# A change to a kernel

A Trainium2 kernel in raw Bass. Each change is traced through the code before it is run; then its result is given, and at the end why.

## The inputs

From the reference program:

~~~python
D_MODEL = 1024
BATCH = 1
SEQ = 128
DEPTH = 2
DEC_BATCH = 1
DEC_SEQ = 256
PAST_LEN = 128
GRID_W = 64
Q_BLOCK = 128
ROPE_BASE = 10000.0
NORM_EPS = 1e-6
DIFF_HEADS = 4
DIFF_QK_DIM = 32
DIFF_V_DIM = 2 * DIFF_QK_DIM
MLA_HEADS = 4
MLA_Q_RANK = 256
MLA_KV_RANK = 128
MLA_NOPE_DIM = 64
MLA_ROPE_DIM = 32
MLA_V_DIM = 64
GQA_HEADS = 8
GQA_KV_HEADS = 2
GQA_HEAD_DIM = 64
GQA_GROUP = GQA_HEADS // GQA_KV_HEADS
MIX_WIDTH = DIFF_HEADS * DIFF_V_DIM + MLA_HEADS * MLA_V_DIM + GQA_HEADS * GQA_HEAD_DIM
IN_SIZES = (DIFF_HEADS * 2 * DIFF_QK_DIM, DIFF_HEADS * 2 * DIFF_QK_DIM, DIFF_HEADS * DIFF_V_DIM,
            MLA_Q_RANK, MLA_KV_RANK, MLA_ROPE_DIM,
            GQA_HEADS * GQA_HEAD_DIM, GQA_KV_HEADS * GQA_HEAD_DIM, GQA_KV_HEADS * GQA_HEAD_DIM)
PEER_HEADS = 8
PEER_N_KEYS = 128
PEER_N_EXPERTS = PEER_N_KEYS * PEER_N_KEYS
PEER_KEY_DIM = 256
PEER_TOPK = 16
PEER_BLOCK = 128
kernel_name = "hybrid_diffusion_peer_trunk_step"
~~~

The reference program's inputs, by name, type and shape:

~~~text
x_prompt: float32 [1, 128, 1024]
x_sample: float32 [1, 256, 1024]
c: float32 [1, 1024]
cache_diff_k: float32 [1, 2, 128, 4, 2, 32]
cache_diff_v: float32 [1, 2, 128, 4, 64]
cache_mla_ckv: float32 [1, 2, 128, 128]
cache_mla_krope: float32 [1, 2, 128, 32]
cache_gqa_k: float32 [1, 2, 128, 2, 64]
cache_gqa_v: float32 [1, 2, 128, 2, 64]
c_ctx: float32 [1024]
w_mod: float32 [2, 1024, 6144]
b_mod: float32 [2, 6144]
w_in: float32 [2, 1024, 1952]
diff_lambda: float32 [2, 4, 32]
diff_subln_g: float32 [2, 64]
mla_q_norm_g: float32 [2, 256]
mla_kv_norm_g: float32 [2, 128]
mla_w_uq: float32 [2, 256, 384]
mla_w_ukv: float32 [2, 128, 512]
gqa_q_norm_g: float32 [2, 64]
gqa_k_norm_g: float32 [2, 64]
w_out: float32 [2, 1024, 1024]
ln1_g: float32 [2, 1024]
ln1_b: float32 [2, 1024]
ln2_g: float32 [2, 1024]
ln2_b: float32 [2, 1024]
peer_wq: float32 [2, 1024, 2048]
peer_keys: float32 [2, 8, 2, 128, 128]
peer_u: float32 [2, 16384, 1024]
peer_v: float32 [2, 16384, 1024]
~~~

## The kernel

This version passes the check below. Parts that the changes do not touch are left out, as marked.

~~~python
import math
from contextlib import ExitStack
import concourse.bass as bass
from concourse import mybir
F32 = mybir.dt.float32
I32 = mybir.dt.int32
U32 = mybir.dt.uint32
ALU = mybir.AluOpType
ACT = mybir.ActivationFunctionType
X = mybir.AxisListType.X
P = 128
D = 1024
KT = D // P
L = 2
PAST = 128
GRID_W = 64
EPS = 1e-6
ALPHA = (2 * L) ** 0.25
N_EXP = 128 * 128
TOPK = 16
R_HEADS = 8
SLOTS = R_HEADS * TOPK
AQ, AK, AV, CQ, CKV, KR, GQ, GK, GV, WIN = 0, 256, 512, 768, 1024, 1152, 1184, 1696, 1824, 1952
CA_K, CA_V, CA_CKV, CA_KR, CA_GK, CA_GV, CA_N = 0, 256, 512, 640, 672, 800, 928
G_Q, G_K, G_SUB, G_KV, G_CQ, G_N = 0, 64, 128, 192, 320, 576
WT = 2048 + 256
IN_T = 8
IN_C = WIN // IN_T
OUT_T = 4
WQ_T = 8
MOD_T = 4
UQ_N = 384
UKV_N = 512
MATS = 20
SCALE = [32 ** -0.5] * 8 + [96 ** -0.5] * 4 + [64 ** -0.5] * 8
RING = 15
WRING = 3
HALF = SLOTS // 2
STRIP = 512
GELU_C = (2 / math.pi) ** 0.5
RROWS = 2
BLOCKS = {"P": (0,), "S": (1, 2)}
KEYS = {"P": 1, "S": 3}
KV = 3840
AREA = KV + 3968
def lambda_init(l):
    return 0.8 - 0.6 * math.exp(-0.3 * l)
COST = {"mod": 2.8, "ln1": (5.5, 2.8), "h_t": 2.5, "win": 6.8, "prep": (1.2, 7, 2.6, 3), "k_t": 2, "q_t": 4, "q_rope": 1.5,
        "qm_t": 1, "cache_t": 2, "kv_mla": 5, "heads": 2, "mix": 1, "wout": 3.6, "ln_x": (2.5, 5.2, 2.5),
        "ln_h": (5.2, 2.5), "route": 1.5, "topk": 4.7, "pick": (4.4, 6.5, 4.4, 6.5), "fin": (1.3, 6.5, 2.5), "idx_t": 1}
def cost_of(x):
    c = COST[x[0]]
    return c[x[4]] if type(c) is tuple else c
PREP_PIECES = {"P": 2, "S": 4}
HEAD_TURNS = 3
WIN_ORDER = (3, 4, 5, 6, 7, 0, 1, 2)
def ln1_steps(l, s, b):
    return [("ln1", l, s, b, 0), ("ln1", l, s, b, 1), ("h_t", l, s, b, 0)]
def win_steps(l, s):
    out = []
    for n in WIN_ORDER:
        out.append(("win", l, s, n, 0))
        if n == 4:
            out += [("prep", l, s, b, 0) for b in BLOCKS[s]]
        if n == 7:
            out += [("prep", l, s, b, i) for b in BLOCKS[s] for i in range(1, max(PREP_PIECES[s] - 1, 2))]
    if s == "S":
        out += [("prep", l, s, b, 3) for b in BLOCKS[s]]
    return out
def key_steps(l, s):
    out = [("k_t", l, s, b, 0) for b in BLOCKS[s]]
    if s == "S":
        out += [("cache_t", l, s, 0, 0)]
    return out + [("kv_mla", l, s, 0, 0)]
def block_steps(l, s, b):
    out = [("q_t", l, s, b, 0), ("q_rope", l, s, b, 0), ("qm_t", l, s, b, 0)]
    out += [("heads", l, s, b, i) for i in range(MATS + HEAD_TURNS)]
    out += [("mix", l, s, b, 0), ("h_t", l, s, b, 1)]
    out += [("wout", l, s, b, n) for n in range(OUT_T)]
    out += [("ln_x", l, s, b, i) for i in range(3)] + [("ln_h", l, s, b, i) for i in range(2)] + [("h_t", l, s, b, 2)]
    for n in range(WQ_T + 1):
        out += [("route", l, s, b, n)]
        if n >= 2:
            out += [("topk", l, s, b, n - 2)]
        if n - 2 == R_HEADS // 2 - 1:
            out += [("pick", l, s, b, i) for i in (0, 1)]
    return out + [("topk", l, s, b, R_HEADS - 1)] + [("pick", l, s, b, i) for i in (2, 3)] + [("idx_t", l, s, b, 0)]
def mod_steps(l, rows_=range(6)):
    return [("mod", l, "", row, c) for row in rows_ for c in range(MOD_T)]
def fill(steps, fillers, after):
    out, todo, due = [], list(fillers), 0
    for x in steps:
        out.append(x)
        due += after.get(x[0], 0)
        out += todo[:int(due)]
        todo, due = todo[int(due):], due % 1
    return out + todo
def weave(l, b, during_u, during_v):
    out = []
    cost, done = sum(cost_of(x) for x in during_u), 0
    u = 0
    def u_to(n):
        nonlocal u
        while u < n:
            at = min(n, u // HALF * HALF + HALF)
            out.append(("u", l, "", b, (u, at - u)))
            u = at
            if u % HALF == 0:
                out.append(("gelu", l, "", b, u // HALF - 1))
    for x in during_u:
        out.append(x)
        done += cost_of(x)
        u_to(int(SLOTS * done / cost))
    u_to(SLOTS)
    cost, done = sum(cost_of(x) for x in during_v), 0
    v = 0
    def v_to(n):
        nonlocal v
        while v < n:
            at = min(n, v // HALF * HALF + HALF)
            if v == HALF:
                out.append(("wdiag", l, "", b, 1))
            out.append(("v", l, "", b, (v, at - v)))
            v = at
    for x in during_v:
        out.append(x)
        done += cost_of(x)
        v_to(int(HALF // 2 * done / cost) * 4)
    v_to(SLOTS)
    return out + [("fin", l, "", b, 0)]
def fin_rest(l, b):
    return [("fin", l, "", b, i) for i in (1, 2)]
def early_mod(x):
    return x[0] == "mod" and x[1] == 0 and x[3] < 5
def plan():
    p, s1, s2 = ln1_steps(0, "P", 0), ln1_steps(0, "S", 1), ln1_steps(0, "S", 2)
    win = win_steps(0, "P")
    first = mod_steps(0, (1,))
    steps = [("cond", 0, "", 0, 0)] + first[:2] + p[:1] + first[2:] + mod_steps(0, (0,)) + p[1:]
    steps += win[:1] + s1[:1] + win[1:2] + s1[1:2] + win[2:5] + s1[2:] + s2[:1] + win[5:6] + s2[1:2] + win[6:9] + s2[2:] + win[9:]
    prompt = key_steps(0, "P") + block_steps(0, "P", 0)
    cut = prompt.index(("pick", 0, "P", 0, 1)) + 1
    steps += fill(prompt[:cut], mod_steps(0, (2, 3, 4)), {"k_t": 1, "q_t": 1, "heads": 0.45})
    def to_mix(l, s, b):
        own = block_steps(l, s, b)
        at = own.index(("wout", l, s, b, 0))
        return own[:at], own[at:]
    sample = win_steps(0, "S")
    turned = [x for x in sample if x[0] == "prep" and x[4] > 1]
    steps += weave(0, 0, prompt[cut:] + mod_steps(0, (5,)) + [x for x in sample if x not in turned],
                   turned + key_steps(0, "S") + block_steps(0, "S", 1))
    early, late = to_mix(0, "S", 2)
    steps += weave(0, 1, fin_rest(0, 0) + early, late + mod_steps(1, (0, 1)))
    steps += weave(0, 2, fin_rest(0, 1) + fill(ln1_steps(1, "P", 0) + win_steps(1, "P"), mod_steps(1, (2, 3)), {"win": 1}),
                   fill(key_steps(1, "P") + block_steps(1, "P", 0), mod_steps(1, (4, 5)),
                        {"k_t": 1, "q_t": 1, "mix": 1, "wout": 1, "ln_x": 1}))
    steps += weave(1, 0, fin_rest(0, 2) + ln1_steps(1, "S", 1) + ln1_steps(1, "S", 2) + win_steps(1, "S"),
                   key_steps(1, "S") + block_steps(1, "S", 1))
    early, late = to_mix(1, "S", 2)
    steps += weave(1, 1, fin_rest(1, 0) + early, late)
    steps += weave(1, 2, fin_rest(1, 1), []) + fin_rest(1, 2)
    return steps
def rows_wanted(x):
    kind, l, s, b, e = x
    st = {"P": 0, "S": 1}.get(s, int(b > 0))
    if kind == "ln1" and b == 2:
        return ()
    return tuple(16 * l + (2 * r + st if r < 6 else 6 + r) for r in
                 {("ln1", 1): (1, 0), ("ln_x", 0): (2,), ("ln_x", 2): (6, 7), ("ln_h", 1): (4, 3),
                  ("fin", 0): (5,), ("fin", 2): (8, 9)}.get((kind, e), ()))
def with_rows(steps):
    def after(i, x):
        kind, l, s, b, e = x
        if kind == "fin":
            return i - 2 if e == 0 else steps.index((kind, l, s, b, 0))
        if kind == "ln1":
            return steps.index((kind, l, s, b, 0)) - 1
        return steps.index({0: ("wout", l, s, b, OUT_T - 2), 2: ("ln_x", l, s, b, 0)}[e] if kind == "ln_x" else
                           ("ln_x", l, s, b, 2))
# ... lines 180 to 189 left out
STEPS = with_rows(plan())
MODS = [x for x in STEPS if x[0] == "mod"]
EARLY = sum(early_mod(x) for x in MODS)
def route_banks(e, mm):
    return (mm + 1, mm) if e == 1 else (mm, mm + (e < WQ_T))
def banks_used(x):
    kind, l, s, i, e = x
    if early_mod(x):
        return 0, 0
    if kind == "heads":
        return int(e < MATS), int(2 <= e < MATS + 2)
    if kind == "route":
        return (e < WQ_T) + (e > 0), 0
    return {"idx_t": (0, 1), "gelu": (0, 1), "cond": (0, 1), "mod": (1, 0), "row": (2, 0), "h_t": (0, 2), "win": (1, 0), "k_t": (0, 2), "q_t": (1, 2), "qm_t": (0, 1),
            "cache_t": (0, 2), "kv_mla": (4 + KEYS.get(s, 0), 0), "wout": (1, 0)}.get(kind, (0, 0))
def walk():
    mm = t = slot = 0
    for x in STEPS:
        yield x, mm, t, slot
        a, b = banks_used(x)
        mm, t = mm + a, t + b
        if x[0] in "uv":
            slot += x[4][1]
GATHERS = [(x[0], (3 * x[1] + x[3]) * SLOTS + x[4][0] + i) for x in STEPS if x[0] in "uv" for i in range(x[4][1])]
def pair(i):
    return i // HALF * HALF + i % 4 * 16 + i % HALF // 4
def load_plan():
    at = list(enumerate(STEPS))
    tiles = []
    for i, (kind, l, s, b, e) in at:
# ... lines 220 to 222 left out
            tiles.append([("win", l, b), i, i])
# ... lines 224 to 228 left out
            tiles.append([("wout", l, e), i, i])
# ... lines 230 to 242 left out
def trunk_program(nc, t_in, t_out):
    with ExitStack() as ctx:
        def sb(name, shape, dt=F32):
            return ctx.enter_context(nc.sbuf_tensor(name, shape, dt))
        def ps(name, shape):
            return ctx.enter_context(nc.psum_tensor(name, shape, F32))
        def sem(name):
            return ctx.enter_context(nc.semaphore(name))
        expert = sb("expert", [P, RING, D])
# ... lines 252 to 254 left out
        hT = sb("hT", [P, KT, 3 * P])
# ... lines 256 to 260 left out
        ident = sb("ident", [P, P])
# ... lines 262 to 277 left out
        gate = sb("gate", [P, 2, SLOTS])
        eidx_t = sb("eidx_t", [P, 2, P], I32)
        dots = sb("dots", [P, SLOTS])
        acts = sb("acts", [P, 2, 2, HALF])
        acts_t = sb("acts_t", [P, P])
        gelu = sb("gelu", [P, 2, HALF])
        strip = sb("strip", [P, 4, STRIP])
        acc = ps("acc", [P, D])
        mmb = [ps(f"mmb{i}", [P, 512]) for i in range(2)]
        trb = [ps(f"trb{i}", [P, 512]) for i in range(2)]
        ob = [ps(f"ob{i}", [P, 512]) for i in range(2)]
        def cut(t, at, shape):
            n = int(math.prod(shape))
            v = t[:, at:at + n]
            if len(shape) == 2:
                v = v.rearrange("p (a b) -> p a b", b=shape[1])
            if len(shape) == 3:
                v = v.rearrange("p (a b c) -> p a b c", b=shape[1], c=shape[2])
            return v
        def proj(b):
            j = max(b - 1, 0)
            return wide[:, j * WIN:(j + 1) * WIN]
        def part(l, b):
            return (3 * l + b) % 2
        def views(first, last, *shapes):
            out, at = [], first
            for shape in shapes:
                out.append(cut(area, at, shape))
                at += int(math.prod(shape))
            assert at <= last, (at, last)
            return out
# ... lines 309 to 328 left out
        mod_added = sem("mod_added")
# ... lines 330 to 333 left out
        t_full = sem("t_full")
        t_free = sem("t_free")
# ... lines 336 to 338 left out
        o_free = sem("o_free")
# ... lines 340 to 352 left out
        h_placed = sem("h_placed")
        dot_ready = sem("dot_ready")
# ... lines 355 to 361 left out
        acc_read = sem("acc_read")
# ... lines 363 to 366 left out
        def counter():
            seen = {}
            def count(name, n=1):
                seen[name] = seen.get(name, 0) + n
                return seen[name]
            return count
# ... lines 373 to 417 left out
        def _(pool):
# ... lines 419 to 424 left out
            for (kind, l, s, b, e), mm, t, slot in walk():
# ... lines 426 to 430 left out
                for k in range(k0, k0 + n):
# ... lines 432 to 435 left out
                    if kind == "v" and k == 0:
                        pool.wait_ge(t_free, at_idx[l, b] + 1)
                    if g >= RING:
                        was, i = GATHERS[g - RING]
                        pool.wait_ge(dot_ready if was == "u" else slot_done, i + 1)
                    if kind == "u":
                        at = eidx[:, part(l, b), k:k + 1]
# ... lines 443 to 446 left out
        @block.tensor
        def _(pe):
            n = counter()
            tile = 0
            def mm_bank(u):
                if u >= 2:
                    pe.wait_ge(mm_free, u - 1)
                return mmb[u % 2]
            def t_bank(u):
                if u >= 2:
                    pe.wait_ge(t_free, u - 1)
                return trb[u % 2]
            def weights():
                nonlocal tile
                pe.wait_ge(w_in_slot[tile % WRING], 16 * (tile // WRING + 1))
                tile += 1
                return wt[:, (tile - 1) % WRING, :]
            for (kind, l, s, b, e), mm, t, slot in walk():
                B = BLOCKS.get(s, ())
                NB, KB = len(B), KEYS.get(s, 0)
                K = KB * P
                j = max(b - 1, 0)
                cols = slice(j * P, (j + 1) * P)
                if kind == "cond":
                    pe.wait_ge(cond_in, 32)
                    pe.wait_ge(cond_silu, 1)
                    pe.transpose(t_bank(t)[:, 0:16], cond_rows, ident[0:16, 0:16]).then_inc(t_full, 1)
                if kind == "mod":
                    k = n("mods") - 1
                    early = early_mod((kind, l, s, b, e))
                    if k == 0:
                        pe.wait_ge(t_free, 1)
                    if early and k >= 2:
                        pe.wait_ge(mod_added, k - 1)
                    bank = acc[:, k % 2 * 512:k % 2 * 512 + 256] if early else mm_bank(mm)
                    w = weights()
                    at = 30 - 16 * l - 2 * b
                    for kt in range(KT):
                        q = 32 * (kt % 4)
                        m = pe.matmul(bank[q:q + 32, 0:256], csp[:, kt, at:at + 32], w[:, kt * 256:(kt + 1) * 256],
                                      start=kt < 4, stop=kt >= 4, skip_group_check=True)
                    m.then_inc(mod_full if early else mm_full, 1)
                if kind == "row":
                    pe.wait_ge(mod_added, n("mods", 0))
                    for half in range(2):
                        pe.matmul(mm_bank(mm + half)[:], sel[:, e:e + 1].to_broadcast([P, P]),
# ... lines 493 to 502 left out
                if kind == "win":
                    if b == WIN_ORDER[0]:
                        pe.wait_ge(t_free, t)
                    bank = mm_bank(mm)
                    w = weights()
# ... lines 508 to 512 left out
                if kind == "wout":
                    if e == 0:
                        pe.wait_ge(t_free, t)
                    bank = mm_bank(mm)
                    w = weights()
# ... lines 518 to 521 left out
                if kind == "k_t":
                    pe.wait_ge(prep_done, n("prep"))
                    pe.wait_ge(mm_free, mm)
                    p = proj(b)
# ... lines 526 to 557 left out
                if kind == "cache_t":
# ... lines 559 to 563 left out
                    bank = t_bank(t + 1)
                    pe.transpose(bank[0:96, 0:P], cache[:, CA_KR - 64:CA_GK], ident[:]).then_inc(t_full, 1)
                if kind == "kv_mla":
                    pe.wait_ge(t_free, t)
                    ukv = weights()[:, 0:UKV_N].rearrange("p (h c) -> p h c", h=4)
                    for h in range(4):
# ... lines 570 to 576 left out
                if kind == "heads":
                    if e == 0:
                        pe.wait_ge(mm_free, mm)
                        pe.wait_ge(t_free, t)
                        at_mm, at_t = {}, {}
                    def scores(m, u):
# ... lines 583 to 594 left out
                    def turns(m, u):
                        bank = t_bank(u)
                        pe.wait_ge(mm_free, at_mm[m] + 1)
                        for kb in range(KB):
                            tr = pe.transpose(bank[:, kb * P:(kb + 1) * P], E[:, m % 2, kb * P:(kb + 1) * P], ident[:])
                        tr.then_inc(t_full, 1)
                        at_t[m] = u
                    def values(m, kb):
                        own = kb < NB
                        src = proj(B[kb]) if own else cache
                        if m < 8:
                            c = (AV if own else CA_V) + 64 * (m // 2)
                        elif m < 12:
                            return vm[:, kb, 64 * (m - 8):64 * (m - 7)]
                        else:
                            c = (GV if own else CA_GV) + 64 * ((m - 12) // 4)
                        return src[:, c:c + 64]
                    def outputs(m):
                        if m % 8 == 0:
                            use = n("obank") - 1
                            if use >= 2:
                                pe.wait_ge(o_free, use - 1)
                        obank = ob[(n("obank", 0) - 1) % 2]
                        pe.wait_ge(t_free, at_t[m] + 1)
                        for kb in range(KB):
                            o = pe.matmul(obank[:, (m % 8) * 64:(m % 8) * 64 + 64],
                                          ET[:, m % 2, kb * P:(kb + 1) * P], values(m, kb),
                                          start=kb == 0, stop=kb == KB - 1)
                        if m % 8 == 7 or m == MATS - 1:
                            o.then_inc(o_full, 1)
                    if e < MATS:
                        scores(e, mm)
                    if 2 <= e < MATS + 2:
                        turns(e - 2, t)
                    if e >= 3:
                        outputs(e - 3)
                if kind == "route":
                    if e == 0:
                        pe.wait_ge(t_free, t)
                        at_wq = {}
                    at_q, at_s = route_banks(e, mm)
                    def queries():
                        bank = mm_bank(at_q)
                        w = weights()
                        for i in range(2):
                            for kt in range(KT):
                                m = pe.matmul(bank[:, i * P:(i + 1) * P], w[:, kt * 256 + i * P:kt * 256 + (i + 1) * P],
                                              hT[:, kt, b * P:(b + 1) * P], start=kt == 0, stop=kt == KT - 1)
                        m.then_inc(mm_full, 1)
                        at_wq[e] = at_q, w
                    def scored():
                        use, w = at_wq[e - 1]
                        bank = mm_bank(at_s)
                        pe.wait_ge(mm_free, use + 1)
                        for i in range(2):
                            m = pe.matmul(bank[:, i * P:(i + 1) * P], qT[:, (e - 1) % 2, i, :],
                                          w[:, 2048 + i * P:2048 + (i + 1) * P], start=True, stop=True)
                        m.then_inc(mm_full, 1)
# ... lines 653 to 658 left out
                if kind == "idx_t":
                    pe.wait_ge(idx_ready, 2 * (3 * l + b + 1))
                    bank = t_bank(t)
                    for half in range(2):
                        m = pe.transpose(bank[:, half * P:(half + 1) * P], e1_twice[:, half * P:(half + 1) * P], ident[:])
                    m.then_inc(t_full, 1)
                if kind == "gelu":
                    pe.wait_ge(act_ready, 2 * (3 * l + b) + e + 1)
                    pe.transpose(t_bank(t)[:, 0:P], acts[:, e].rearrange("p i c -> p (i c)"), ident[:]).then_inc(t_full, 1)
                if kind == "u" and e[0] == 0:
                    if 3 * l + b > 0:
                        pe.wait_ge(acc_read, 3 * l + b)
                    for kt in range(KT):
                        pe.transpose(acc[:, kt * P:(kt + 1) * P], hT[:, kt, b * P:(b + 1) * P], ident[:]).then_inc(h_placed, 1)
                if kind == "v":
                    k0, cnt = e
                    for k in range(k0, k0 + cnt, 4):
                        g = slot + k - k0
                        h, c = k // HALF, k % HALF // 4
                        if k == 0:
                            pe.wait_ge(dot_ready, SLOTS * (3 * l + b + 1))
                        if k % HALF == 0:
                            pe.wait_ge(strip_ready, 2 * (3 * l + b) + h + 1)
                        at = 32 * c
                        for i, half in ((0, 0), (1, 0), (0, 1), (2, 0), (1, 1), (3, 0), (2, 1), (3, 1)):
                            cs = slice(half * 512, half * 512 + 512)
                            if half == 0:
                                pe.wait_ge(landed[(g + i) % RING], 16 * ((g + i) // RING + 1))
                            m = pe.matmul(acc[32 * i:32 * i + 32, cs], strip[:, i, at:at + 32],
                                          expert[:, (g + i) % RING, cs], start=k < 4, stop=False,
# ... lines 689 to 692 left out
        def _(act):
            n = counter()
            def link(ins):
                ins.then_inc(a_seq, 1)
                act.wait_ge(a_seq, n("a_seq"))
            def mm_copy(dst, src_of, u):
                act.wait_ge(mm_full, n("mm_full"))
                act.activation(dst, src_of(mmb[u % 2]), ACT.Copy).then_inc(mm_free, 1)
            def weigh(src):
                for q in range(2):
                    rows_ = slice(HALF * q, HALF * q + HALF)
                    act.activation(strip[rows_, :, q:STRIP:34],
                                   src[rows_, q:P:2].rearrange("p (i c) -> p i c", i=4), ACT.Copy).then_inc(strip_half, 1)
                act.wait_ge(strip_half, n("strip_half", 2))
                act.sem_inc(strip_ready, 1)
            def t_wait(u):
                act.wait_ge(t_full, n("t_full"))
                return trb[u % 2]
            act.wait_ge(cond_in, 32)
            act.activation(cond_e, cond_rows, ACT.Exp, scale=-1.0).then_inc(cond_exp, 1)
            for (kind, l, s, b, e), mm, t, slot in walk():
                B = BLOCKS.get(s, ())
                NB, KB = len(B), KEYS.get(s, 0)
                K = KB * P
                j = max(b - 1, 0)
                cols = slice(j * P, (j + 1) * P)
                if kind == "cond":
                    bank = t_wait(t)
                    act.wait_ge(mods_zero, 2)
                    act.activation(csp[:, :, 30:32], bank[:, 0:16].rearrange("p (s c) -> p c s", s=2), ACT.Copy
                                   ).then_inc(t_free, 1)
                if (kind, l, b, e) == ("h_t", 0, 1, 0):
                    act.wait_ge(lam_dots, 2 * L)
# ... lines 726 to 728 left out
                elif kind == "mod":
                    n("mm_full")
                    act.wait_ge(mod_added, n("mods"))
                    if mm > 0:
                        act.wait_ge(mm_free, mm)
# ... lines 734 to 740 left out
                if kind == "h_t":
                    for half in range(2):
                        bank = t_wait(t + half)
                        act.activation(hT[:, 4 * half:4 * half + 4, b * P:(b + 1) * P],
                                       bank[:].rearrange("p (a c) -> p a c", a=4), ACT.Copy).then_inc(t_free, 1)
                if kind == "win":
                    if b == WIN_ORDER[0] and s == "S":
# ... lines 748 to 752 left out
                if kind == "k_t":
                    bank = t_wait(t)
                    act.activation(kdT[:, :, cols], bank[:, 0:256].rearrange("p (a c) -> p a c", a=2), ACT.Copy)
                    act.activation(kgT[:, cols], bank[:, 256:384], ACT.Copy)
                    act.activation(ckvT[:, cols], bank[:, 384:512], ACT.Copy).then_inc(t_free, 1)
                    bank = t_wait(t + 1)
                    for h in range(4):
                        m = act.activation(kmT[64:96, h, cols], bank[64:96, 0:P], ACT.Copy)
                    m.then_inc(t_free, 1)
                if kind == "q_t":
                    routed = n("routed", 2) - 2
# ... lines 764 to 766 left out
                    act.activation(qdT, bank[:, 0:256].rearrange("p (a c) -> p a c", a=2), ACT.Copy, scale=SCALE[0])
                    act.activation(cqT, bank[:, 256:512].rearrange("p (a c) -> p a c", a=2), ACT.Copy).then_inc(t_free, 1)
                    bank = t_wait(t + 1)
                    act.activation(qgT, bank[:].rearrange("p (a c) -> p a c", a=4), ACT.Copy, scale=SCALE[-1]
                                   ).then_inc(t_free, 1)
                    mm_copy(qm, lambda bk: bk[:, 0:UQ_N], mm)
                if kind == "qm_t":
                    bank = t_wait(t)
                    act.activation(qmT[0:96], bank[0:96, :].rearrange("p (a c) -> p a c", a=4), ACT.Copy,
                                   scale=SCALE[8]).then_inc(t_free, 1)
                if kind == "cache_t":
                    kc = slice(2 * P, 3 * P)
# ... lines 779 to 792 left out
                    def turned(m, u):
                        bank = t_wait(u)
                        act.activation(ET[:, m % 2, 0:K], bank[:, 0:K], ACT.Copy).then_inc(t_free, 1)
# ... lines 796 to 817 left out
                    def scored():
                        head = n("head") - 1
                        if head >= 2:
                            act.wait_ge(topk_done, head - 1)
                        mm_copy(rs[:, (e - 1) % 2], lambda bk: bk[:, 0:256].rearrange("p (i c) -> p i c", i=2), at_s)
# ... lines 823 to 859 left out
        def _(v):
            n = counter()
            def link(ins):
                ins.then_inc(v_seq, 1)
                v.wait_ge(v_seq, n("v_seq"))
            def inv_sqrt(dst, src, scale):
                w = src.shape[-1]
                link(v.tensor_scalar(newton[:, 0:w], src, scale, EPS, ALU.mult, ALU.add))
                newton_steps(dst)
            def newton_steps(dst):
                w = dst.shape[-1]
                val, t = newton[:, 0:w], newton[:, 12:12 + w]
                link(v.tensor_scalar(t.bitcast(U32), val.bitcast(U32), 1, None, ALU.logical_shift_right))
                link(v.tensor_scalar(dst.bitcast(U32), t.bitcast(U32), -1.0, float(0x5F3759DF), ALU.mult, ALU.add))
                for _ in range(3):
                    link(v.tensor_tensor(t, dst, dst, ALU.mult))
                    link(v.scalar_tensor_tensor(out=t, in0=t, scalar=-0.5, in1=val, op0=ALU.mult, op1=ALU.mult))
                    link(v.scalar_tensor_tensor(out=dst, in0=t, scalar=1.5, in1=dst, op0=ALU.add, op1=ALU.mult))
            def normed(dst, src):
                for c in range(2):
                    link(v.bn_stats(small[:, 16 + 6 * c:22 + 6 * c], src[:, c * 512:(c + 1) * 512]))
                link(v.bn_aggr(small[:, 28:30], small[:, 16:28]))
                inv_sqrt(small[:, 30:31], small[:, 29:30], 1.0)
                link(v.tensor_scalar(dst, src, small[:, 28:29], small[:, 30:31], ALU.subtract, ALU.mult))
            def squares(p, c0, c1, dst):
                link(v.tensor_tensor_reduce(t1[:, 0:c1 - c0], p[:, c0:c1], p[:, c0:c1], 1.0, 0.0,
                                            ALU.mult, ALU.add, dst))
            def rms(p, c0, c1, g0, l, scale):
                link(v.scalar_tensor_tensor(out=p[:, c0:c1], in0=p[:, c0:c1], scalar=scale,
                                            in1=gain[:, l, g0:g0 + c1 - c0], op0=ALU.mult, op1=ALU.mult))
            def head_squares(p, heads):
                w = heads * 64
                link(v.tensor_tensor(t1[:, 0:w], p, p, ALU.mult))
                link(v.tensor_reduce(small[:, 34:34 + heads], t1[:, 0:w].rearrange("p (h d) -> p h d", d=64), X, ALU.add))
            def head_rms(p, heads, gains):
                p3 = p.rearrange("p (h d) -> p h d", d=64)
                link(v.tensor_tensor(p3, p3, small[:, 34:34 + heads].unsqueeze(2).to_broadcast([P, heads, 64]), ALU.mult))
                for h0, h1, g in gains:
                    link(v.tensor_tensor(p3[:, h0:h1], p3[:, h0:h1], g.unsqueeze(1).to_broadcast([P, h1 - h0, 64]),
                                         ALU.mult))
            def rotate(p3, groups, half, table):
                w = 2 * half
                cos, sin = table[:, 0:w], table[:, w:2 * w]
                a = t1[:, 0:groups * w].rearrange("p (g w) -> p g w", w=w)
                c = t2[:, 0:groups * w].rearrange("p (g w) -> p g w", w=w)
                link(v.tensor_tensor(a, p3, cos.unsqueeze(1).to_broadcast([P, groups, w]), ALU.mult))
                link(v.tensor_tensor(c[:, :, 0:half], p3[:, :, half:w],
                                     sin[:, 0:half].unsqueeze(1).to_broadcast([P, groups, half]), ALU.mult))
                link(v.tensor_tensor(c[:, :, half:w], p3[:, :, 0:half],
                                     sin[:, half:w].unsqueeze(1).to_broadcast([P, groups, half]), ALU.mult))
                link(v.tensor_tensor(p3, a, c, ALU.add))
            def row():
                k = n("row") - 1
                v.wait_ge(mm_free, at_row[k] + 2)
                return rows[:, k % RROWS, :]
# ... lines 915 to 931 left out
            def lambdas():
                v.wait_ge(const_in, 16 * N_CONST)
                for l in range(L):
                    for i in range(2):
                        v.tensor_tensor_reduce(t1[:, 64 * l + 32 * i:64 * l + 32 * i + 32],
                                               dlam[:, l, 64 * i:64 * i + 32], dlam[:, l, 64 * i + 32:64 * i + 64], 1.0,
                                               0.0, ALU.mult, ALU.add, small[:, 2 * l + i:2 * l + i + 1]
                                               ).then_inc(lam_dots, 1)
                    link(v.tensor_scalar(gain[:, l, G_SUB:G_KV], gain[:, l, G_SUB:G_KV], 1.0 - lambda_init(l), None,
                                         ALU.mult))
            def lambda_ends():
                v.wait_ge(lam_exp, 1)
                for l in range(L):
                    link(v.tensor_scalar(neglam[:, l:l + 1], small[:, 9 + 2 * l:10 + 2 * l],
                                         small[:, 8 + 2 * l:9 + 2 * l], -lambda_init(l), ALU.subtract, ALU.add))
            full = 0
            for (kind, l, s, b, e), mm, t, slot in walk():
                B = BLOCKS.get(s, ())
                NB, KB = len(B), KEYS.get(s, 0)
                K = KB * P
                p = proj(b) if kind == "prep" else None
                full += banks_used((kind, l, s, b, e))[0] if kind != "heads" else 0
                if kind == "mod":
# ... lines 955 to 962 left out
                    if k > 0:
                        v.wait_ge(mod_added, k)
                    v.tensor_tensor(mods[:, cs_], mods[:, cs_], src, ALU.add).then_inc(mod_added, 1)
                if kind == "row":
                    at_row.append(mm)
# ... lines 968 to 971 left out
                if kind == "ln1" and e == 0:
                    v.wait_ge(t_free, t)
                    if l == 0:
                        v.wait_ge(x_in if b > 0 else xp_in, 32 if b > 0 else 16)
# ... lines 976 to 1013 left out
                if kind == "heads":
# ... lines 1015 to 1020 left out
                        v.tensor_reduce(neg_max[:, m:m + 1], mmb[at_mm[m] % 2][:, 0:K], X, ALU.max, negate=True
                                        ).then_inc(nmax_ready, 1)
                    for m0 in {11: (0,), 19: (8,), 22: (16,)}.get(e, ()):
                        use = n("obank") - 1
                        cnt = min(8, MATS - m0)
                        v.wait_ge(o_full, use + 1)
                        link(v.reciprocal(small[:, 46:46 + cnt], row_sum[:, m0:m0 + cnt]))
                        dst = od if m0 == 0 else tok[:, 64 * (m0 - 4):64 * (m0 - 4 + cnt)]
                        v.tensor_tensor(dst.rearrange("p (h d) -> p h d", d=64),
                                        ob[use % 2][:, 0:64 * cnt].rearrange("p (h d) -> p h d", d=64),
                                        small[:, 46:46 + cnt].unsqueeze(2).to_broadcast([P, cnt, 64]),
                                        ALU.mult).then_inc(o_free, 1)
                        v.wait_ge(o_free, use + 1)
                    diff = tok[:, 0:256]
                    if e == 13:
                        pair = od.rearrange("p (h c d) -> p h c d", c=2, d=64)
                        link(v.scalar_tensor_tensor(out=diff.rearrange("p (h d) -> p h d", d=64), in0=pair[:, :, 1],
                                                    scalar=neglam[:, l:l + 1], in1=pair[:, :, 0],
                                                    op0=ALU.mult, op1=ALU.add))
# ... lines 1040 to 1099 left out
                if kind == "pick":
# ... lines 1101 to 1104 left out
                    if e == 0 and at_idx_t is not None:
                        v.wait_ge(t_free, at_idx_t + 1)
                    if i == 0:
                        v.tensor_copy(i16f[:, h0:h0 + nh],
# ... lines 1109 to 1137 left out
                        v.sem_inc(idx_ready, 1)
                if kind == "u":
                    k0, cnt = e
                    if k0 == 0:
                        v.wait_ge(h_placed, KT * (3 * l + b + 1))
                    for k in range(k0, k0 + cnt):
                        g = slot + k - k0
                        r = g % RING
                        v.wait_ge(landed[r], 16 * (g // RING + 1))
                        v.tensor_tensor_reduce(expert[:, r, :], expert[:, r, :], acc[:], 1.0, 0.0,
                                               ALU.mult, ALU.add, dots[:, k:k + 1]).then_inc(dot_ready, 1)
                if kind == "gelu":
                    sl = slice(e * HALF, (e + 1) * HALF)
                    xs, poly, th = dots[:, sl], gelu[:, 0, :], gelu[:, 1, :]
                    v.wait_ge(dot_ready, SLOTS * (3 * l + b) + HALF * (e + 1))
                    link(v.tensor_tensor(poly, xs, xs, ALU.mult))
                    link(v.tensor_scalar(poly, poly, 0.044715 * GELU_C, GELU_C, ALU.mult, ALU.add))
                    v.tensor_tensor(poly, poly, xs, ALU.mult).then_inc(tanh_in, 1)
                    if at_act_t is not None:
                        v.wait_ge(t_free, at_act_t + 1)
                    at_act_t = t
                    v.wait_ge(tanh_out, 2 * (3 * l + b) + e + 1)
# ... lines 1160 to 1165 left out
                if kind == "fin":
                    z = tmp[:, 0:D]
                    if e == 0:
                        r = row()
                        v.wait_ge(slot_done, SLOTS * (3 * l + b + 1))
                        v.tensor_tensor(z, acc[:], r, ALU.mult).then_inc(acc_read, 1)
                        v.wait_ge(acc_read, n("acc"))
                        v.sem_inc(rows_used, 1)
                    if e == 1:
# ... lines 1175 to 1183 left out
N_CONST = 4
_OUTS = (("y_prompt", (P, D)), ("y_sample", (2 * P, D)), ("diff_k", (L, P, 256)), ("diff_v", (L, P, 256)),
         ("mla_ckv", (L, P, 128)), ("mla_krope", (L, P, 32)), ("gqa_k", (L, P, 128)), ("gqa_v", (L, P, 128)))
def _tiled(w, width):
    import numpy as np
    layers, rows, cols = w.shape
    v = w.reshape(layers, rows // P, P, cols // width, width)
    return np.ascontiguousarray(v.transpose(0, 3, 2, 1, 4)).reshape(layers, cols // width, P, rows // P * width)
def _rotary():
    import numpy as np
    f = np.float32
    t = np.arange(2 * P)
    out = []
    for dim in (32, 64):
        n = dim // 4
        inv = f(10000.0) ** (-np.arange(n, dtype=f) / f(n))
        ang = np.concatenate([(t // GRID_W).astype(f)[:, None] * inv, (t % GRID_W).astype(f)[:, None] * inv], axis=-1)
        c, s = np.cos(ang), np.sin(ang)
        out += [c, c, -s, s]
    return np.ascontiguousarray(np.concatenate(out, axis=-1).reshape(2, P, 192).transpose(1, 0, 2), dtype=f)
def kernel(x_prompt, x_sample, c, cache_diff_k, cache_diff_v, cache_mla_ckv, cache_mla_krope,
# ... lines 1205 to 1210 left out
    A = np.asarray
# ... lines 1212 to 1218 left out
    arrays = {
        "ident": np.eye(P, dtype=np.float32),
        "iota": np.tile(np.arange(TOPK, dtype=np.float32), (P, 1)),
# ... lines 1222 to 1241 left out
    t_in = {k: nc.dram_tensor(f"in_{k}", v.shape, F32, kind="ExternalInput").ap() for k, v in arrays.items()}
    t_out = {k: nc.dram_tensor(f"out_{k}", shape, F32, kind="ExternalOutput").ap() for k, shape in _OUTS}
# ... lines 1244 to 1251 left out
~~~

## The check

Each version is built for the chip and then run in the instruction-level simulator with its race detector on. The run must end, and the outputs must be finite and agree with the reference within bounds. A version can fail by a data race, a semaphore race, a deadlock, NaN or inf, wrong values, a read of memory that it has not written, or a refusal by the build. The simulator fills memory that was never written with NaN and refuses most reads of bytes that still belong to an earlier tile.

## Change 1, to the kernel above

~~~diff
--- before.py
+++ after.py
@@ -95,41 +95,37 @@
         out += todo[:int(due)]
         todo, due = todo[int(due):], due % 1
     return out + todo
-def weave(l, b, during_u, during_v):
+LEAD = HALF + 8
+BLEND = "u" * LEAD + ("vvvv" + "uuuu") * ((SLOTS - LEAD) // 4) + "v" * (SLOTS - (SLOTS - LEAD))
+H_BACK = 96
+def weave(l, b, side):
     out = []
-    cost, done = sum(cost_of(x) for x in during_u), 0
-    u = 0
-    def u_to(n):
-        nonlocal u
-        while u < n:
-            at = min(n, u // HALF * HALF + HALF)
-            out.append(("u", l, "", b, (u, at - u)))
-            u = at
-            if u % HALF == 0:
-                out.append(("gelu", l, "", b, u // HALF - 1))
-    for x in during_u:
+    cost, done = sum(cost_of(x) for x in side), 0
+    count = {"u": 0, "v": 0}
+    def gathers_to(n):
+        while sum(count.values()) < n:
+            at = sum(count.values())
+            kind = BLEND[at]
+            k = count[kind]
+            run = len(BLEND[at:n]) - len(BLEND[at:n].lstrip(kind))
+            if kind == "v":
+                run = -(-run // 4) * 4
+                if k == HALF:
+                    out.append(("wdiag", l, "", b, 1))
+            run = min(run, k // HALF * HALF + HALF - k)
+            out.append((kind, l, "", b, (k, run)))
+            count[kind] += run
+            if kind == "u" and count[kind] % HALF == 0:
+                out.append(("gelu", l, "", b, count[kind] // HALF - 1))
+    gathers_to(4)
+    for x in side:
         out.append(x)
         done += cost_of(x)
-        u_to(int(SLOTS * done / cost))
-    u_to(SLOTS)
-    cost, done = sum(cost_of(x) for x in during_v), 0
-    v = 0
-    def v_to(n):
-        nonlocal v
-        while v < n:
-            at = min(n, v // HALF * HALF + HALF)
-            if v == HALF:
-                out.append(("wdiag", l, "", b, 1))
-            out.append(("v", l, "", b, (v, at - v)))
-            v = at
-    for x in during_v:
-        out.append(x)
-        done += cost_of(x)
-        v_to(int(HALF // 2 * done / cost) * 4)
-    v_to(SLOTS)
-    return out + [("fin", l, "", b, 0)]
-def fin_rest(l, b):
-    return [("fin", l, "", b, i) for i in (1, 2)]
+        gathers_to(4 + int((2 * SLOTS - 4) * done / cost))
+    gathers_to(2 * SLOTS)
+    return out
+def fins(l, b):
+    return [("fin", l, "", b, i) for i in range(3)]
 def early_mod(x):
     return x[0] == "mod" and x[1] == 0 and x[3] < 5
 def plan():
@@ -141,24 +137,25 @@
     prompt = key_steps(0, "P") + block_steps(0, "P", 0)
     cut = prompt.index(("pick", 0, "P", 0, 1)) + 1
     steps += fill(prompt[:cut], mod_steps(0, (2, 3, 4)), {"k_t": 1, "q_t": 1, "heads": 0.45})
-    def to_mix(l, s, b):
-        own = block_steps(l, s, b)
-        at = own.index(("wout", l, s, b, 0))
-        return own[:at], own[at:]
-    sample = win_steps(0, "S")
-    turned = [x for x in sample if x[0] == "prep" and x[4] > 1]
-    steps += weave(0, 0, prompt[cut:] + mod_steps(0, (5,)) + [x for x in sample if x not in turned],
-                   turned + key_steps(0, "S") + block_steps(0, "S", 1))
-    early, late = to_mix(0, "S", 2)
-    steps += weave(0, 1, fin_rest(0, 0) + early, late + mod_steps(1, (0, 1)))
-    steps += weave(0, 2, fin_rest(0, 1) + fill(ln1_steps(1, "P", 0) + win_steps(1, "P"), mod_steps(1, (2, 3)), {"win": 1}),
-                   fill(key_steps(1, "P") + block_steps(1, "P", 0), mod_steps(1, (4, 5)),
-                        {"k_t": 1, "q_t": 1, "mix": 1, "wout": 1, "ln_x": 1}))
-    steps += weave(1, 0, fin_rest(0, 2) + ln1_steps(1, "S", 1) + ln1_steps(1, "S", 2) + win_steps(1, "S"),
-                   key_steps(1, "S") + block_steps(1, "S", 1))
-    early, late = to_mix(1, "S", 2)
-    steps += weave(1, 1, fin_rest(1, 0) + early, late)
-    steps += weave(1, 2, fin_rest(1, 1), []) + fin_rest(1, 2)
+    steps += weave(0, 0, prompt[cut:] + mod_steps(0, (5,)) + win_steps(0, "S") + key_steps(0, "S") + block_steps(0, "S", 1))
+    steps += weave(0, 1, fins(0, 0) + block_steps(0, "S", 2) + mod_steps(1, (0, 1)))
+    steps += weave(0, 2, fins(0, 1) + fill(ln1_steps(1, "P", 0) + win_steps(1, "P"), mod_steps(1, (2, 3)), {"win": 1})
+                   + fill(key_steps(1, "P") + block_steps(1, "P", 0), mod_steps(1, (4, 5)),
+                          {"k_t": 1, "q_t": 1, "mix": 1, "wout": 1, "ln_x": 1}))
+    steps += weave(1, 0, fins(0, 2) + ln1_steps(1, "S", 1) + ln1_steps(1, "S", 2) + win_steps(1, "S") + key_steps(1, "S")
+                   + block_steps(1, "S", 1))
+    steps += weave(1, 1, fins(1, 0) + block_steps(1, "S", 2))
+    steps += weave(1, 2, fins(1, 1)) + fins(1, 2)
+    return with_h(steps)
+def with_h(steps):
+    for i in range(3 * L):
+        l, b = divmod(i, 3)
+        at = next(j for j, x in enumerate(steps) if x[0] == "h_t" and x[1] == l and x[3:] == (b, 2))
+        if i > 0:
+            was = divmod(i - 1, 3)
+            at = max(at, next(j for j, x in enumerate(steps) if x[0] == "v" and (x[1], x[3]) == was and x[4][0] >= H_BACK))
+        assert at < steps.index(("u", l, "", b, (0, 4)))
+        steps = steps[:at + 1] + [("h_b", l, "", b, 0)] + steps[at + 1:]
     return steps
 def rows_wanted(x):
     kind, l, s, b, e = x
@@ -284,8 +281,9 @@
         strip = sb("strip", [P, 4, STRIP])
         acc = ps("acc", [P, D])
         mmb = [ps(f"mmb{i}", [P, 512]) for i in range(2)]
-        trb = [ps(f"trb{i}", [P, 512]) for i in range(2)]
-        ob = [ps(f"ob{i}", [P, 512]) for i in range(2)]
+        hb = ps("hb", [P, D])
+        trb = ps("trb", [P, 512])
+        ob = ps("ob", [P, 512])
         def cut(t, at, shape):
             n = int(math.prod(shape))
             v = t[:, at:at + n]
@@ -453,9 +451,9 @@
                     pe.wait_ge(mm_free, u - 1)
                 return mmb[u % 2]
             def t_bank(u):
-                if u >= 2:
-                    pe.wait_ge(t_free, u - 1)
-                return trb[u % 2]
+                if u >= 1:
+                    pe.wait_ge(t_free, u)
+                return trb
             def weights():
                 nonlocal tile
                 pe.wait_ge(w_in_slot[tile % WRING], 16 * (tile // WRING + 1))
@@ -611,13 +609,10 @@
                         return src[:, c:c + 64]
                     def outputs(m):
                         if m % 8 == 0:
-                            use = n("obank") - 1
-                            if use >= 2:
-                                pe.wait_ge(o_free, use - 1)
-                        obank = ob[(n("obank", 0) - 1) % 2]
+                            pe.wait_ge(o_free, n("obank") - 1)
                         pe.wait_ge(t_free, at_t[m] + 1)
                         for kb in range(KB):
-                            o = pe.matmul(obank[:, (m % 8) * 64:(m % 8) * 64 + 64],
+                            o = pe.matmul(ob[:, (m % 8) * 64:(m % 8) * 64 + 64],
                                           ET[:, m % 2, kb * P:(kb + 1) * P], values(m, kb),
                                           start=kb == 0, stop=kb == KB - 1)
                         if m % 8 == 7 or m == MATS - 1:
@@ -665,18 +660,21 @@
                 if kind == "gelu":
                     pe.wait_ge(act_ready, 2 * (3 * l + b) + e + 1)
                     pe.transpose(t_bank(t)[:, 0:P], acts[:, e].rearrange("p i c -> p (i c)"), ident[:]).then_inc(t_full, 1)
-                if kind == "u" and e[0] == 0:
+                if kind == "h_b":
+                    pe.wait_ge(t_free, t)
                     if 3 * l + b > 0:
-                        pe.wait_ge(acc_read, 3 * l + b)
+                        pe.wait_ge(dot_ready, SLOTS * (3 * l + b))
                     for kt in range(KT):
-                        pe.transpose(acc[:, kt * P:(kt + 1) * P], hT[:, kt, b * P:(b + 1) * P], ident[:]).then_inc(h_placed, 1)
+                        pe.transpose(hb[:, kt * P:(kt + 1) * P], hT[:, kt, b * P:(b + 1) * P], ident[:]).then_inc(h_placed, 1)
                 if kind == "v":
                     k0, cnt = e
                     for k in range(k0, k0 + cnt, 4):
                         g = slot + k - k0
                         h, c = k // HALF, k % HALF // 4
-                        if k == 0:
-                            pe.wait_ge(dot_ready, SLOTS * (3 * l + b + 1))
+                        if k == 0 and 3 * l + b > 0:
+                            pe.wait_ge(acc_read, 3 * l + b)
+                        if k == 0 and 3 * l + b == 0:
+                            pe.wait_ge(mod_added, EARLY)
                         if k % HALF == 0:
                             pe.wait_ge(strip_ready, 2 * (3 * l + b) + h + 1)
                         at = 32 * c
@@ -707,7 +705,7 @@
                 act.sem_inc(strip_ready, 1)
             def t_wait(u):
                 act.wait_ge(t_full, n("t_full"))
-                return trb[u % 2]
+                return trb
             act.wait_ge(cond_in, 32)
             act.activation(cond_e, cond_rows, ACT.Exp, scale=-1.0).then_inc(cond_exp, 1)
             for (kind, l, s, b, e), mm, t, slot in walk():
@@ -1027,7 +1025,7 @@
                         link(v.reciprocal(small[:, 46:46 + cnt], row_sum[:, m0:m0 + cnt]))
                         dst = od if m0 == 0 else tok[:, 64 * (m0 - 4):64 * (m0 - 4 + cnt)]
                         v.tensor_tensor(dst.rearrange("p (h d) -> p h d", d=64),
-                                        ob[use % 2][:, 0:64 * cnt].rearrange("p (h d) -> p h d", d=64),
+                                        ob[:, 0:64 * cnt].rearrange("p (h d) -> p h d", d=64),
                                         small[:, 46:46 + cnt].unsqueeze(2).to_broadcast([P, cnt, 64]),
                                         ALU.mult).then_inc(o_free, 1)
                         v.wait_ge(o_free, use + 1)
@@ -1144,7 +1142,7 @@
                         g = slot + k - k0
                         r = g % RING
                         v.wait_ge(landed[r], 16 * (g // RING + 1))
-                        v.tensor_tensor_reduce(expert[:, r, :], expert[:, r, :], acc[:], 1.0, 0.0,
+                        v.tensor_tensor_reduce(expert[:, r, :], expert[:, r, :], hb[:], 1.0, 0.0,
                                                ALU.mult, ALU.add, dots[:, k:k + 1]).then_inc(dot_ready, 1)
                 if kind == "gelu":
                     sl = slice(e * HALF, (e + 1) * HALF)
~~~

### Trace

1. The diff, hunk by hunk.
 - `weave`: one list of side steps; `BLEND` orders u and v gathers; `gathers_to` emits u, v, gelu and wdiag.
 - `fins`: fin 0, 1 and 2 all go into the next weave.
 - `plan`: win, key and block steps go into one side list. `with_h` adds an `h_b` step per block.
 - PSUM: `hb` is new; `trb` and `ob` shrink from two banks to one each.
 - `t_bank` waits `t_free >= u`; `outputs` waits `o_free`.
 - `h_b` on PE transposes hT into `hb`; `v` on PE waits `acc_read` or `mod_added`.
 - ACT `t_wait`, the vector's `ob` read and its u operand `hb` follow the renames.

2. Does PSUM fit? `acc` takes 2 banks, `mmb` 2, `hb` 2 ([P, 1024] fp32 is 4 KiB), `trb` 1 and `ob` 1: 8 of 8. Each transpose into `hb` covers 128 columns inside one bank. VectorE may read PSUM; `tensor_tensor_reduce` takes one PSUM input (`hb[:]`) and one SBUF input, which the Trainium skill allows (at most one from PSUM).

3. Do the counts in `BLEND` close? `LEAD` = 64 + 8 = 72. The string is 72 u, then 14 times (4 v, 4 u), then 72 v. That gives u = 72 + 56 = 128, v = 56 + 72 = 128, length 256.
 First call `gathers_to(4)`: run 4, step `(0, 4)`, the tuple that `with_h` asserts on.
 Middle: a u run stops at 64 through `min(run, ...)` and emits gelu 0. A v run cut by n is rounded up to a multiple of 4; v stretches have lengths 4 and 72 and start aligned, so rounding never enters u.
 u reaches 128 at position 184 with v = 56, giving gelu 1. Then v 56..63, wdiag 1 at k == 64, and v 64..127. Since every v run is at least 4, wdiag is emitted once. The generator is sound.

4. Can a side step be so dear that no v step starts at or above `H_BACK` = 96, leaving `next` empty? Weave (0,1) costs 10.3 + 164.7 + 22.4 = 197.4, so 252/197.4 = 1.28 gathers per unit; the dearest step (7) makes about 9. The window 96..127 holds 32, so a start exists. Weave (1,1), at 175, gives 1.44, about 10. Weave (1,2) has only fins, but its v steps are never searched, because i - 1 ends at (1,1).

5. Is block 0's index data there in time? Weave (0,0) starts after pick 1. The prompt remainder through idx_t costs 4.5 + 18.8 + 10.9 + 1 = 35.2 of about 304, or roughly position 33. u 64 and v 0 (position 72) come later. `pool.wait_ge(t_free, at_idx[l, b] + 1)` guards the v gathers.

6. Ring of 15 with mixed kinds. `GATHERS` holds each slot's kind and number; slot g waits `dot_ready` or `slot_done` at i + 1 for the occupant of g - 15. Slot 72 (v 0) waits for u 57, hence `dot_ready >= 58`. Slot 87 reuses v 0's place and waits `slot_done >= 1`. Every such wait points at an earlier step. `landed[r]` is waited at 16*(g//15 + 1), and DMA g starts only after the reader of g - 15, so a count cannot be filled by another transfer. The `slot_done` increment is in left-out lines.

7. `hb`: who writes before the first read? `h_b` waits `t_free >= t`; its step lies at or after h_t 2, so hT is copied. The vector waits `h_placed >= KT*(3l+b+1)`, 8 for block 0 and 16 for block 1. Overwrite: block 1's `h_b` waits `dot_ready >= 128`, all of block 0's u, which end at position 184 while v 96 is at 224. So PE never writes a bank the vector still reads. A later hT overwrite on ACT waits for transposes that follow `h_b` on PE, and matmuls complete in program order. This closes.

8. `acc`: the old u waits are gone. Block 0's v 0 waits `mod_added >= EARLY` = 20, covering early mods that share these banks. Block 1's waits `acc_read >= 1`, incremented in fin 0, which itself waits `slot_done >= 128`. Is fin 0 ahead of v 0 in step order? It follows u (0, 4) in weaves up to (1,1). In (1,2) it also directly follows the first four gathers. v 0 is at 72. There is no circular wait. `start=k < 4` clears bits per bank and quadrant only at k = 0, and no other matmul targets `acc` during accumulation, so partial sums survive interleaving.

9. The single `trb`. Use 0 has no wait; use 1 waits `t_free >= 1`; use n waits n, so the sole reader (ACT, through `t_wait`) has freed it. In `h_t` ACT copies and increments after each half. The printed `cache_t` takes its second bank after the first; k_t and q_t on PE are left out. In heads, `turns(m)` now needs copy m - 1, which ACT makes after `turns(m - 1)`; nothing printed makes that copy depend on `turns(m)`. The exact ACT order there is left out.

10. The single `ob`: does `outputs(8)` hang? At e = 11 PE issues scores(11), turns(9), then outputs(8), which waits `o_free >= 1`. The vector frees it in its own e = 11, after `o_full >= 1` from outputs(7) at e = 10. Its score maximum there can need at most scores(11), issued by PE ahead of the wait. e = 19 is alike: scores(19), then `o_free >= 2`. The next heads run waits 3, which e = 22 supplied. The first wait is `o_free >= 0`, met at once. Tail uses stay in order, so neither deadlock nor a bank collision arises.

11. Strip, dots and acts. gelu 1 now falls while v still reads the half 0 strip. Does it overwrite it? wdiag 1, which precedes v 64, is a separate step and `strip_ready` is counted per half; the ACT body is left out, but gelu 1 preceded every v before too. `dots` gets block i+1's u only after gelu 1 of block i on the same vector queue, and there the vector waits for gelu 1's reads of `dots` (through `link` and `tanh_out`).

12. Rows. fin 0's row goes after i - 2: normally the last v run or last side step. In weave (1,2) the tail after fin 2 is one v run (68, 60), so i - 2 is fin 2 of (1,1), whose two rows are consumed by then if the function name `after` holds. Insertion lines are left out. fin 0, 1, 2 remain adjacent apart from gathers, their `gelu` and `wdiag` steps, and `row` steps, so `tmp` is not taken by another side step.

13. `h_b` on other engines: `banks_used` gives (0, 0), `"h_b" in "uv"` is false, and no printed branch matches elsewhere. With S layer 0 in `win_steps` order, prep 3 still precedes the key steps, as layer 1 does.

14. Weighing: no printed line yields a fault. The riskiest new access is the vector's read of `hb` against the next block's transposes, closed by `pe.wait_ge(dot_ready, SLOTS * (3 * l + b))` and `h_placed`. The residual risk is a hang at the one-bank `trb` in left-out lines. The forecast is that the check is met.

Verdict before the run: it passes the check (chance of passing: 80 in 100).

### Result

The version passed the check.

## Why change 1 passed

A near version failed with a data race:

~~~text
RaceCondition: Single-core race (core 0)
WRITE(hT) without proper synchronization with prior op READ(hT) which is PE instruction #404, but this WRITE is only synchronized with PE instructions through #399.
Prior Instruction I-7166 :  PE Matmult out=[dt.float32@hb_set+512:[[1024, 128], [1, 128]]] in=[dt.float32@ident_set:[[128, 128], [1, 128]], dt.float32@hT_set+1536:[[3072, 128], [1, 128]]] start_tensor_calc=True stop_tensor_calc=True is_transpose=True tile_size=(128, 128) tile_position=(0, 0)  update:S[h_placed]++1
[cut]
~~~

From that version to this one:

~~~diff
--- before.py
+++ after.py
@@ -662,4 +662,5 @@
                     pe.transpose(t_bank(t)[:, 0:P], acts[:, e].rearrange("p i c -> p (i c)"), ident[:]).then_inc(t_full, 1)
                 if kind == "h_b":
+                    pe.wait_ge(t_free, t)
                     if 3 * l + b > 0:
                         pe.wait_ge(dot_ready, SLOTS * (3 * l + b))
~~~

The weakest place is PE's `h_b`, which transposes `hT` into `hb`. `with_h` can put it directly after the `h_t` step whose copies into `hT` run on ACT. Being later in the step list orders nothing between two engines; a wait must. `pe.wait_ge(t_free, t)` supplies it: `banks_used` gives `h_t` two uses, so `t` at `h_b` counts both halves, and ACT's `.then_inc(t_free, 1)` follows each copy.

The near version lacks only that line. Its message names the read as PE #404, with `hb_set+512` and `hT_set+1536`: kt 4 (4 × 128 and 4 × 384) of block 0, the first tile of the second half. The `WRITE(hT)` was ordered with PE only through #399. The writer is not named; likely it is ACT's `h_t` copy of kt 4 to 7, and #399 the transpose feeding it. kt 0 to 3 are likely ordered because the single-bank `t_bank` waits for the first half to be freed; PE's `h_t` lines are left out. A PE read could thus precede the copy it needs.

In the earlier kernel, PE's `route` with e == 0 stood between `h_t` and the first `u`, and carried `pe.wait_ge(t_free, t)`. The rule, that a cross-engine read needs a semaphore wait that covers its producer, directly or through another engine, comes from the message and from the skill's account of independent engines. The effect on a chip is not run.

The trace in hindsight. Step 7 decided it: it quotes "waits `t_free >= t`" and concludes that `hT` is copied, the line whose removal races. Step 14 ranks a different pair of lines as the closure of the riskiest access, though the near version failed on `t_free`.

Step 4 is false at "the dearest step (7) makes about 9": weave (0,1) holds no `prep`, so its dearest is 6.5, about 8.3 gathers. For (1,1) the "about 10" is about 9.4. Both stay below 32, so the conclusion stands.

Step 6 is false at "Every such wait points at an earlier step": in weave (1,2) the runs u (4, 31) and v (68, 60) are longer than the ring of 15, so some of their gathers wait for an occupant in the same step. That occupant is still an earlier gather, so no circular wait follows.

Steps 6, 9, 10, 11 and 12 leaned on left-out lines: the `slot_done` increment, the order around one-bank `trb`, the score maxima, the `wdiag` body and the row insertion. The pass settles those doubts for the simulator.

To carry over. When a change moves an engine's read of a buffer to directly after the step where another engine fills it, look for a wait on that engine counting the last copy, since a wait in a step formerly in between may have been the only protection.
